# A change to a kernel

A Trainium2 kernel in Tile. Each change is traced through the code before it is run; then its result is given, and at the end why.

## The inputs

From the reference program:

~~~python
D_MODEL = 1024
BATCH = 1
SEQ = 1024
DEPTH = 1
CHUNK = 64
HEAD_DIM = 64
N_HEADS_A = 8
N_HEADS_B = 8
WIDTH_A = N_HEADS_A * HEAD_DIM
WIDTH_B = N_HEADS_B * HEAD_DIM
LEFT_CHUNKS = 8
BAND = (LEFT_CHUNKS + 1) * CHUNK
REL_CLIP = 256
N_REL = 2 * REL_CLIP + 1
SB_BLOCK = 128
D_FF = -(-8 * D_MODEL // (3 * 256)) * 256
IN_COLS = 3 * WIDTH_A + 3 * WIDTH_B + 2 * D_MODEL
DEEPNORM_ALPHA = (2 * DEPTH) ** 0.25
DEEPNORM_BETA = (8 * DEPTH) ** -0.25
LN_EPS = 1e-5
kernel_name = "hybrid_chunk_relbias_stickbreaking_deepnorm"
_drawn_inputs = setup_inputs
def setup_inputs(seed: int = 0) -> dict:
    key = jax.random.key(seed)
    ks = jax.random.split(key, 16)
    D = D_MODEL
    x = jax.random.normal(ks[0], (BATCH, SEQ, D), jnp.float32)
    w_in = jax.random.normal(ks[1], (DEPTH, D, IN_COLS), jnp.float32) * D ** -0.5
    col_scale = jnp.concatenate([
        jnp.ones((2 * WIDTH_A,)), jnp.full((WIDTH_A,), DEEPNORM_BETA),
        jnp.ones((2 * WIDTH_B,)), jnp.full((WIDTH_B,), DEEPNORM_BETA),
        jnp.ones((2 * D,))]).astype(jnp.float32)
    w_in = w_in * col_scale
    b_gate = 0.01 * jax.random.normal(ks[2], (DEPTH, 2 * D), jnp.float32)
    rel_bias = 0.1 * jax.random.normal(ks[3], (DEPTH, N_HEADS_A, N_REL), jnp.float32)
    w_proj_a = jax.random.normal(ks[4], (DEPTH, WIDTH_A, D), jnp.float32) * WIDTH_A ** -0.5
    w_proj_b = jax.random.normal(ks[5], (DEPTH, WIDTH_B, D), jnp.float32) * WIDTH_B ** -0.5
    w_out = jax.random.normal(ks[6], (DEPTH, D, D), jnp.float32) * (D ** -0.5 * DEEPNORM_BETA)
    ln1_g = 1.0 + 0.02 * jax.random.normal(ks[7], (DEPTH, D), jnp.float32)
    ln1_b = 0.02 * jax.random.normal(ks[8], (DEPTH, D), jnp.float32)
    w_ffn_in = jax.random.normal(ks[9], (DEPTH, D, 2 * D_FF), jnp.float32) * D ** -0.5
    w_ffn_out = jax.random.normal(ks[10], (DEPTH, D_FF, D), jnp.float32) * (D_FF ** -0.5 * DEEPNORM_BETA)
    ln2_g = 1.0 + 0.02 * jax.random.normal(ks[11], (DEPTH, D), jnp.float32)
    ln2_b = 0.02 * jax.random.normal(ks[12], (DEPTH, D), jnp.float32)
    return {"x": x, "w_in": w_in, "b_gate": b_gate, "rel_bias": rel_bias,
            "w_proj_a": w_proj_a, "w_proj_b": w_proj_b, "w_out": w_out,
            "ln1_g": ln1_g, "ln1_b": ln1_b, "w_ffn_in": w_ffn_in,
            "w_ffn_out": w_ffn_out, "ln2_g": ln2_g, "ln2_b": ln2_b}
def setup_inputs(seed=0):
    import zlib
    import numpy as np
    out = dict(_drawn_inputs(seed))
    spreads = {}
    factors = {'b_gate': 64.0,
     'rel_bias': 8.0,
     'w_proj_a': 3.309,
     'ln1_g': 2.749,
     'ln1_b': 2.86,
     'ln2_g': 7.991,
     'ln2_b': 8.159}
    for name, (base, spread) in spreads.items():
        noise = np.random.default_rng([zlib.crc32(name.encode()), seed]).standard_normal(out[name].shape)
        drawn = base * np.exp(spread * noise) if base else spread * noise
        out[name] = __import__('jax').numpy.asarray(drawn.astype(out[name].dtype))
    for name, factor in factors.items():
        out[name] = (out[name] * factor).astype(out[name].dtype)
    return out
~~~

## The kernel

This version passes the check below. Parts that the changes do not touch are left out, as marked.

~~~python
from contextlib import ExitStack
import numpy as np
import concourse.bacc as _bacc
import concourse.bass as bass
import concourse.tile as tile
from concourse import bass_utils, mybir
from concourse.masks import make_identity
from concourse._compat import with_exitstack
F32 = mybir.dt.float32
F32R = mybir.dt.float32r
AF = mybir.ActivationFunctionType
ALU = mybir.AluOpType
PSUM = bass.MemoryType.PSUM
DRAM = bass.MemoryType.DRAM
P = 128
S = 1024
D = 1024
KT = D // P
# ... lines 19 to 21 left out
D_FF = 2816
NF = D_FF // P
ALPHA = 2.0 ** 0.25
EPS = 1e-5
BIG = 1e30
HW = 512
LO, HI = slice(0, HW), slice(HW, 2 * HW)
# ... lines 29 to 35 left out
def hybrid_trunk_kernel(ctx: ExitStack, tc, x, xt, w_first, w_v, w_in, b_gate, rel_bias, w_proj,
                        w_out, ln1_g, ln1_b, w_ffn_in, w_ffn_out, ln2_g, ln2_b, out):
    nc = tc.nc
    cst = ctx.enter_context(tc.tile_pool(name="cst", bufs=1))
    sml = ctx.enter_context(tc.tile_pool(name="sml", bufs=4))
    ps = ctx.enter_context(tc.tile_pool(name="ps", bufs=1, space=PSUM))
    dr = ctx.enter_context(tc.tile_pool(name="dr", bufs=1, space=DRAM))
    pool = ctx.enter_context(tc.tile_pool(name="slots", bufs=1))
    def slot(tag, name, dtype=F32):
        return pool.tile([P, 1024], dtype, tag=tag, name=name, bufs=SLOTS[tag])
    turn_of = {}
    def cycle(tags, name, dtype=F32):
        turn_of[tags] = turn_of.get(tags, -1) + 1
        return slot(tags[turn_of[tags] % len(tags)], name, dtype)
    QKV = ("qs", "kh", "kl", "v")
    def bank(tag, name):
        return ps.tile([P, HW], F32, tag=tag, name=name, bufs=BANKS[tag])
    def dram(name, n):
        return [dr.tile([P, 1024], F32, name=f"{name}{i}") for i in range(n)]
    mm = nc.tensor.matmul
    tr = nc.tensor.transpose
    dma = nc.sync.dma_start
    ident = cst.tile([P, P], F32, name="ident")
    make_identity(nc, ident)
    neghalf = cst.tile([P, 1], F32, name="neghalf")
# ... lines 61 to 68 left out
    x1_dr = dram("x1_dr", 8)
    GROUPS = ((0, 5), (5, 11))
# ... lines 71 to 74 left out
    def split(dst_h, dst_l, src):
        return (nc.scalar.copy(dst_h, src),
                nc.vector.tensor_tensor(dst_l, src, dst_h.bitcast(F32), ALU.subtract))
    def mm3(acc, pairs):
        n = len(pairs)
        i = 0
        for lh, ll, rh, rl in pairs:
            mm(acc, lh, rh, start=(i == 0), stop=False)
            mm(acc, lh, rl, start=False, stop=False)
            i += 1
            mm(acc, ll, rh, start=False, stop=(i == n))
    def prep_left(W, nm, src, tag="op", raw="gt"):
# ... lines 87 to 89 left out
    def split_w(raw, nm, tag):
        h = slot(tag, f"{nm}h", F32R)
        l = slot(tag, f"{nm}l", F32R)
        split(h, l, raw)
        return h, l
    def prep_right(W, nm, src, tag, tag_a=None):
# ... lines 96 to 100 left out
        sub = ALU.subtract
# ... lines 102 to 124 left out
        for kt in range(4):
# ... lines 126 to 131 left out
    def pair_steps(nm, W, ops, c, done, xtag="mm"):
        st = {}
# ... lines 134 to 163 left out
    work = []
# ... lines 165 to 167 left out
    V_AT = 5
# ... lines 169 to 179 left out
    for kt in range(4):
# ... lines 181 to 191 left out
    for _ in range(4):
# ... lines 193 to 205 left out
        for ins in instructions:
# ... lines 207 to 212 left out
        cs = (LO, HI)[j % 2]
# ... lines 214 to 222 left out
        put = nc.vector.tensor_tensor
# ... lines 224 to 245 left out
        parts = d.rearrange("(p n) c -> n p c", n=2)
# ... lines 247 to 250 left out
        accs = {(side, half.start): bank("pv" if side and half == HI else "tr",
                                         f"plain{side}_{half.start}")
                for half in (LO, HI) for side in range(2)}
        def part(side, half, k, first, last):
            o = (k // 2 % 2) * HW + side * 2 * P + (k % 2) * P
            wh, wl = (t[:, o:o + P] for t in w0hl[k // 4])
            for n, (lw, rx) in enumerate(((wh, xh), (wh, xl), (wl, xh))):
                mm(accs[side, half.start], lw, rx[k][:, half], start=(first and n == 0),
                   stop=(last and n == 2))
# ... lines 260 to 277 left out
    def project(i):
# ... lines 279 to 286 left out
        def out_qk(side):
            scale = (-0.125 if pair < 4 else 0.125) if side == "1" else 1.0
# ... lines 289 to 300 left out
        def done(name, acc):
            if name == "21":
                nc.scalar.copy(c("21"), acc)
                out("1")
            elif name == "12":
                out("2")
        return pair_steps(f"p{i}", Wa[i], ops_x, c, done, "pv" if i == 3 else "mm")
# ... lines 308 to 310 left out
        for n, (blk, tags) in enumerate(((0, ("gt", "gt")), (3, ("gt", "kp")), (2, ("kp", "kp")))):
# ... lines 312 to 314 left out
        for n, blk in ((0, 0), (2, 2), (1, 3)):
# ... lines 316 to 320 left out
    def v_prepare(p):
        put, sub = nc.vector.tensor_tensor, ALU.subtract
        v_ops[p] = []
        for h in range(2):
            X, U, Z, Y = (v_src[n][h] for n in range(4))
            hi, lo = (slot("op", f"v{s}{p}_{h}", F32R) for s in "hl")
            src = {1: X, 2: Z, 5: X, 3: U, 4: Z}.get(p)
            if src is None:
                src = Y if p == 6 else slot("gt", f"wv1_{p}{h}")
# ... lines 330 to 338 left out
    def v_steps():
        bx, by, tiles = [None] * 4, [None] * 4, {}
# ... lines 341 to 347 left out
        def done(name, j, src):
            hi, lo = tile_of(name, j)
            split(hi, lo, src)
            br, t = int(name in ("12", "22")), j + 4 * int(name[0] == "2")
            dma(v_dr[br][:, t * 1024:(t + 1) * 1024], tiles[name, j])
        def step(p, following):
            accs = by if p in (2, 5, 3) else bx
            first = p in (1, 2, 5)
            def run():
                if following:
                    v_prepare(following)
                if first:
                    for j in range(4):
                        tag = ("mm", "mm", "sc", "sc")[j] if accs is by else ("tr", "tr", "tr", "pv")[j]
                        accs[j] = bank(tag, f"v{p}_{j}")
                for h in range(2):
                    for j in range(4):
                        for i in range(2):
                            kt = 2 * h + i
                            xh_, xl_ = (x[:, j * P:(j + 1) * P] for x in ops_x[p][kt])
                            wh, wl = (w[:, (LO, HI)[i]] for w in v_ops[p][h])
                            for n, (a, b) in enumerate(((xh_, wh), (xh_, wl), (xl_, wh))):
                                mm(accs[j], a, b, start=(first and kt == n == 0),
                                   stop=(kt == 3 and n == 2), skip_group_check=True)
                for j in range(4):
                    acc = spread(accs[j])
                    if p == 4:
                        done("21", j, acc)
                        continue
                    name = {1: "11", 2: "11", 6: "12", 3: "12", 5: "22", 7: "22"}[p]
                    raw = tile_of(name, j)[1]
                    if p in (1, 6, 5):
                        nc.scalar.copy(raw, acc)
                    else:
                        nc.vector.tensor_tensor(raw, acc, raw, ALU.add)
                        done(name, j, raw)
# ... lines 384 to 396 stand in the diff
        for j in range(first):
            steps[j][0]()
            steps[j][1]()
        then()
        for i in range(n):
            rest = steps[i][2:] if i < first else steps[i]
            for j, p in enumerate(rest):
                p()
                if i == wide:
# ... lines 406 to 411 left out
                if j == 0 and i + 1 < n and i + 1 != then_right:
                    right(i + 1)
                if j == 2 and i + 2 == then_right:
                    right(i + 2)
                if j == 1 and i + 2 < n and wide not in (i + 1, i + 2):
                    left(i + 2)
                aside(i)
            also(i)
    def begin_w(srcs, name, raw, hl, lo_eng, in_turn=False):
        r = raw(f"wr_{name}")
        srcs = srcs if isinstance(srcs, list) else [(slice(0, 1024), srcs)]
        for cs, src in srcs:
            ins = dma(r[:, cs], src)
            if in_turn:
                tc.keep_in_program_order(ins)
        def end(tied=False, rest=None):
            hi = hl(f"wh_{name}", F32R)
            lo = hl(f"wl_{name}", F32R)
            def part(cs):
                for ins in (nc.scalar.copy(hi[:, cs], r[:, cs]),
                            lo_eng.tensor_tensor(lo[:, cs], r[:, cs], hi[:, cs].bitcast(F32),
                                                 ALU.subtract)):
                    if tied:
                        tc.keep_in_program_order(ins)
            if rest is None:
                part(slice(0, 1024))
            else:
                part(LO)
                rest.append(lambda: part(HI))
            return hi, lo
# ... lines 442 to 460 stand in the diff
        take = lambda name, dtype=F32: cycle(QKV, name, dtype)
        srcs = [(cs, w_proj[2 * cc + j][:, br * HW:(br + 1) * HW])
                for j, cs in enumerate((LO, HI))]
        for d, t in zip(wp_dr[i], load_w(srcs, f"proj{i}", take, take, nc.vector)):
            dma(d, t.bitcast(F32))
    def of(tag):
        return lambda name, dtype=F32: slot(tag, name, dtype)
    def begin_gate(i, lo_eng):
        return begin_w(w_in[24 + (i % 2) * 8 + i // 2], f"g{i}", of("op"), of("op"), lo_eng)
    def gate(i, w, half_way, freed=None):
        gt = slot("gt", f"gate{i}")
        acc = [bank("mm", f"gps{i}_{hf}") for hf in range(1 if freed is None else 2)]
        def part(hf, k):
            ks = slice(k * P, (k + 1) * P)
            for j, (lw, rx) in enumerate(((w[0], xh), (w[0], xl), (w[1], xh))):
                mm(acc[hf], lw[:, ks], rx[k][:, (LO, HI)[hf]], start=(k == j == 0),
                   stop=(k == KT - 1 and j == 2))
                yield 1.0
        def take(hf):
            nc.scalar.copy(gt[:, (LO, HI)[hf]], acc[hf])
        if freed is None:
            for hf in range(2):
# ... lines 483 to 511 left out
    Wa[1]["R"] = slot("gt", "wRp1")
    dma(Wa[1]["R"], w_in[work[1][3]])
    take()
    s_sums(2)
    prep_left(Wa[3], "p3", w_in[work[3][2]], raw="kp")
    right_sums_b(Wa[1], "p1", "op")
    s_sums(3)
    def rest_of_start():
        right_sums_a(Wa[1], "p1", "op")
        for kt in range(4):
            s13_split(kt, LO, HI)
        for kt in range(4):
            s13_split(kt, HI, LO)
        prep_last(Wa[1], "p1", "kp")
    def right_or_v(i):
        if i + 1 == V_AT:
            v_load()
            v_prepare(1)
        else:
# ... lines 531 to 537 stand in the diff
        i, h = hd["i"], hd["h"]
        n = 2 * i + h
        rows = slice(h * P, (h + 1) * P)
        for key in ("qs", "kh", "kl"):
            t = hd[key] = slot(key, f"{key}{n}", F32R)
            if key == "qs":
                dma(t.bitcast(F32), q_dr[i][rows])
            else:
                src = k_dr[i][rows].rearrange("(p n) c -> p n c", n=2)
                j = ("kh", "kl").index(key)
                dma(t.bitcast(F32), src[:, j:j + 1].broadcast_to([DH, 2, S]))
        if hd["br"] == 0:
            hd["end_bias"] = rel_bias_tile(hd)
    def load_v(hd):
# ... lines 552 to 554 left out
        src = v_dr[n // 8].rearrange("p (t n c) -> p n t c", t=8, n=8)
        dma(hd["v"].bitcast(F32), src[:, n % 8])
    def scores(name, hd, b, c0, n):
        q = hd["qs"][:, b * P:(b + 1) * P]
        ksl = slice(b * P + c0, b * P + c0 + n)
        sc = bank("sc", name)
# ... lines 561 to 568 left out
    def rel_bias_tile(hd):
        head = hd["n"]
        braw = slot("kp", f"braw{head}")
        src = rel_dr[head:head + 1, 0:640]
        dma(braw[:, 0:640],
            bass.AP(tensor=src.tensor, offset=src.offset, ap=[[1, P], [1, 640]]))
        def end(tied=True):
            bias = hd["bias"] = slot("kp", f"bias{head}")
            ins = nc.scalar.activation(bias[:, 0:640], braw[:, 0:640][:, ::-1], AF.Copy, scale=-1.0)
            if tied:
                tc.keep_in_program_order(ins)
            eng = nc.vector if tied else nc.gpsimd
            eng.memset(bias[0:DH, 576:640], BIG)
            eng.memset(bias[DH:P, 0:DH], BIG)
# ... lines 583 to 587 left out
    def soft_block(hd, b, s):
# ... lines 589 to 591 left out
        st = sml.tile([P, 4], F32, name=f"st_{nm}", tag="st", bufs=8)
        cuts = [(0, 320), (320, 320)] if w == 640 else [(0, w)]
        for i, (c0, n) in enumerate(cuts):
            sc = scores(f"sc_{nm}_{i}", hd, b, c0, n)
# ... lines 596 to 601 left out
        nc.scalar.activation(s[:, 0:w], s[:, 0:w], AF.Exp, bias=st[:, m:m + 1],
                             scale=-1.0, accum_out=st[:, 2:3])
# ... lines 604 to 607 left out
    aside = []
# ... lines 609 to 614 left out
    def stick_block(hd, b, be):
# ... lines 616 to 620 left out
        c1 = max((4 - b) * P, 320)
        cuts = [(0, c1), (c1, w - c1)] if b < 4 else [(0, w)]
        for c0, n in cuts:
            sc = scores(f"sc_{nm}_{c0}", hd, b, c0, n)
# ... lines 625 to 639 left out
        q0 = 4 * g
        nm = f"{'ab'[br]}{hd['n']}_{g}"
        pv = []
# ... lines 643 to 698 left out
    def fill_all():
# ... lines 700 to 705 left out
        end = begin_proj(0, 0)
        ends = {}
# ... lines 708 to 719 left out
        for cc in range(4):
            if cc < 3:
                end = begin_proj(0, cc + 1)
            for j in range(2):
# ... lines 724 to 728 left out
                for hf, cs in enumerate((LO, HI)):
                    acc = bank("mm", f"yAps{c}_{hf}")
# ... lines 731 to 751 left out
    def begin_proj(br, cc):
        hl = [slot("op", f"wy{p}{br}_{cc}", F32R) for p in "hl"]
# ... lines 754 to 762 left out
    def begin_y(i):
        raw = slot("op", f"yraw{i}")
# ... lines 765 to 781 left out
    def fill_until(t):
        while state["t"] < t and not state["done"]:
            try:
                state["t"] += next(fill)
            except StopIteration:
                state["done"] = True
    heads = []
    for i in range(8):
        ytile = []
        def yt_of(i=i, ytile=ytile):
            if not ytile:
                ytile.append(slot("yt", f"yt{i}"))
            return ytile[0]
        for h in range(2):
            heads.append(dict(br=i // 4, h=h, n=(i % 4) * 2 + h, yt=yt_of, i=i))
    wunits, vsteps = [], []
    for hd in heads:
        for g in range(2):
            box = []
            for j in range(4):
                def unit(hd=hd, g=g, j=j, box=box):
                    if j == 0:
                        box.extend(weight_tiles(f"{'ab'[hd['br']]}{hd['n']}_{g}", g))
                    (soft_block, stick_block)[hd["br"]](hd, 4 * g + j, box[j])
# ... lines 806 to 821 stand in the diff
    nhead = 12
    goal = 0.0
    for hd in heads[:2]:
        load_qk(hd)
    heads[0]["end_bias"](False)
    load_v(heads[0])
    for si, (hd, g, st, box) in enumerate(vsteps):
        hidx, pos = si // nhead, si % nhead
        if hidx < 14 and pos == 8:
            load_qk(heads[hidx + 2])
            if hidx < 6:
                later.append([3, heads[hidx + 2]["end_bias"]])
        if pos == 4:
            if hidx < 15:
# ... lines 836 to 845 stand in the diff
        if hidx == 7 and pos in (3, 4):
            if pos == 4:
                fill_until(goal + 2)
            goal += pos - 1 + pos // 4
        elif hd["br"] == 0 and pos in (3, 5):
            goal += 4 - pos
        if hd["br"] == 0 and pos == 2:
            fill_until(goal + 0.5)
        tied = False
        while wi < min(hidx * 8 + LEAD[hd["br"]][pos], len(wunits)):
# ... lines 856 to 858 left out
        if hidx == 7 and pos == 4:
            tied = True
            fill_until(goal)
        elif tied:
# ... lines 863 to 867 left out
        if st == 0:
            steps_of[(hidx, g)] = value_steps(hd, g, box)
        turn, mult = steps_of[(hidx, g)][st]
# ... lines 871 to 876 left out
        last = goal
        goal += FILL[hidx] / nhead
        fill_until(0.5 * (last + goal))
        if early and g == 0:
            pend.pop(0)()
        pend.append(mult)
        wait = hd["br"] == 0 and st == LAG
        while len(pend) > LAG + wait:
            pend.pop(0)()
        fill_until(goal)
# ... lines 887 to 927 stand in the diff
            if n < 6:
                next_w = begin_proj(1, (2, 1, 0)[n // 2])()
        gB = slot("kp", f"gB{c}")
        dma(gB, g_dr[2 * c + 1])
        squash(gB, c, 1)
        if c in kept:
            mA = kept[c]
        else:
            mA = slot("op", f"mA{c}")
            dma(mA, m_dr[c])
        for hf, cs in enumerate((LO, HI)):
            acc = bank(("sc", "mm")[hf], f"yBps{c}_{hf}")
            mm3(acc, [(w[0][:, ks], w[1][:, ks], yh[4 + k][:, cs], yl[4 + k][:, cs])
                      for k, ks in ((k, slice((c % 2) * HW + k * P, (c % 2) * HW + (k + 1) * P))
                                    for k in range(4))])
# ... lines 943 to 995 stand in the diff
        for kt in kts:
            tps = []
            for k in (kt, kt + 4):
                tp = bank("tr", f"x1ps{hf}_{k}")
                for j in range(4):
                    ins = tr(tp[:, j * P:(j + 1) * P],
                             acc_t[4 * hf + j][:, k * P:(k + 1) * P], ident)
                    if j == k == 0:
                        tc.keep_in_program_order(ins)
                tps.append(tp)
            if hf == 0:
                raw = slot("op", f"x1raw{kt}")
                for i in range(2):
                    o = slot("xt", f"x1A1{i}_{kt}", F32R)
                    part = raw[:, (LO, HI)[i]]
                    nc.scalar.copy(part, tps[i])
                    split(o[:, LO], o[:, HI], part)
                    ops_1[1 + i].append((o[:, LO], o[:, HI]))
                x1raw.append(raw)
            else:
                low = slot("kp", f"x1low{kt}")
                for i, (o, to) in enumerate(((cycle(QKV, f"x1A21_{kt}", F32R), ops_21),
                                             (slot("pt", f"x1A22_{kt}", F32R), ops_1[4]))):
                    part = low[:, (LO, HI)[i]]
                    nc.scalar.copy(part, tps[i])
                    split(o[:, LO], o[:, HI], part)
                    to.append((o[:, LO], o[:, HI]))
# ... lines 1023 to 1029 stand in the diff
            split(h, l, src)
            ops_1[pa].append((h[:, LO], l[:, LO]))
            ops_1[pb].append((h[:, HI], l[:, HI]))
        for kt in range(4):
            raw, low = x1raw[kt], x1low[kt]
            put(low[:, HI], low[:, LO], low[:, HI], ALU.add)
            put(low[:, LO], raw[:, LO], low[:, LO], sub)
            put(raw[:, LO], low[:, HI], raw[:, LO], sub)
            put(raw[:, HI], raw[:, HI], raw[:, LO], sub)
            split_two(raw, 6, 3, ("xt",), kt)
        for kt in range(4):
            split_two(x1low[kt], 7, 5, QKV, kt)
    g1 = bcast(ln1_g, slot("kp", "ln1g"))
    b1 = bcast(ln1_b, slot("kp", "ln1b"))
    Wf = [dict() for _ in range(NF)]
    def left_f(f):
        prep_left(Wf[f], f"f{f}", w_ffn_in[f], "bw" if f == 2 else "op")
    def right_f(f):
        prep_right(Wf[f], f"f{f}", w_ffn_in[NF + f], "bw")
        if f > 1:
            prep_last(Wf[f], f"f{f}", "op")
    def plain_half(half, x1, between=lambda: None):
        accs = []
        for key, tag in (("hl", "mm"), ("hr", "sc")):
            accs.append(bank(tag, f"plain{key}_{half.start}f"))
            wh, wl = Wf[0][key]
# ... lines 1056 to 1065 left out
    def up_steps(f):
# ... lines 1067 to 1075 left out
        def done(name, acc):
            if name == "11":
                nc.scalar.activation(c("11"), c("11"), AF.Silu)
            elif name == "12":
                nc.vector.tensor_tensor(c("12"), c("12"), c("11"), ALU.mult)
            elif name == "21":
                h = tl["h"]
                nc.scalar.activation(h[:, HI], acc, AF.Silu)
                nc.vector.tensor_tensor(h[:, HI], h[:, HI], c("22"), ALU.mult)
                h_tiles[f] = h
                if f % 2:
                    pieces.extend(left_sums(f // 2))
        return pair_steps(f"f{f}", Wf[f], ops_1, c, done, "pv" if f == 2 else "mm")
    h_tiles, pieces = {}, []
    def left_sums(q):
        g = next(g for g, (q0, q1) in enumerate(GROUPS) if q0 <= q < q1)
        i = q - GROUPS[g][0]
        a, b = h_tiles.pop(2 * q), h_tiles.pop(2 * q + 1)
        def out(p, src):
            def piece():
                o = slot("pt" if q == NF // 2 - 1 else "op", f"sl{q}_{p}", F32R)
                split(o[:, LO], o[:, HI], src)
                dma(s_dr[g][p][:, i * 1024:(i + 1) * 1024], o.bitcast(F32))
            return piece
        def put(dst, in0, in1, op):
            return lambda: nc.vector.tensor_tensor(dst, in0, in1, op)
        a_lo, a_hi, b_lo, b_hi = a[:, LO], a[:, HI], b[:, LO], b[:, HI]
        return [out(1, a_lo), out(4, b_hi),
                put(b_hi, a_hi, b_hi, ALU.add), put(a_hi, a_lo, a_hi, ALU.subtract),
                out(5, b_hi), put(a_lo, b_hi, a_lo, ALU.subtract), out(2, b_lo),
                out(7, a_hi), put(b_lo, b_lo, a_lo, ALU.subtract), out(6, a_lo), out(3, b_lo)]
    def next_piece(i):
        if pieces:
            pieces.pop(0)()
    taken = []
    def take_in(tt, cs, acc, scale=ALPHA):
        t = acc_t[tt][:, cs]
# ... lines 1113 to 1185 stand in the diff
        first_h.extend(slot("yt", n) for n in ("gt0", "h0"))
    plain_half(LO, ops_1[1] + ops_1[2], second_half)
    prep_last(Wf[1], "f1", "op")
    run_pairs([up_steps(f) for f in range(1, NF)], lambda i: left_f(i + 1) if i > 1 else None,
              lambda i: right_f(i + 1), first=2, aside=next_piece, then=plain_rest)
    acc_t = [slot("op", f"x1_{tt}") for tt in range(8)]
    raw_tags = ((("gt",) * 3 + ("kp",) * 2, ("kp",) * 2 + ("bw",) * 3),
                (("yt",) * 3 + ("pt",) * 3, ("gt",) * 3 + ("kp",) * 3))
    RIGHT = (QKV * 2 + ("bw",) * 2, ("bw",) * 9 + QKV * 2)
    steps = [(g, p) for g in range(len(GROUPS)) for p in ORDER]
    END = len(steps) - 1
    raw, lefts, rights = {}, {}, {}
    def load_acc(tts):
        for tt in tts:
            dma(acc_t[tt], x1_dr[tt])
    def load_right(g, side):
        q0 = GROUPS[g][0]
        raw[g, side] = [slot(tag, f"wd{side}_{q0 + i}") for i, tag in enumerate(raw_tags[g][side])]
        for i, t in enumerate(raw[g, side]):
            dma(t, w_ffn_out[q0 + i, side])
# ... lines 1206 to 1210 left out
    def right_piece(s, i):
        g, p = steps[s]
        sub, put = ALU.subtract, nc.vector.tensor_tensor
# ... lines 1214 to 1222 left out
        t, cs = {1: (L, LO), 2: (L, HI), 5: (L, LO), 3: (R, HI), 6: (R, HI), 7: (R, LO),
                 4: (L, HI)}[p]
# ... lines 1225 to 1231 left out
        for _ in range(min(n, len(todo))):
            todo.pop(0)()
    def take_down(g, p, t, acc, cs, dst):
# ... lines 1235 to 1237 left out
        else:
            nc.vector.tensor_tensor(t[:, dst], acc[:, cs], t[:, dst], ALU.add)
    bx, by = [None] * 4, [None] * 4
    def accumulate(s, j, cuts=((0, HW),), between=lambda: None):
        g, p = steps[s]
        n = GROUPS[g][1] - GROUPS[g][0]
        accs = by if p in (2, 5, 3) else bx
        fresh = p in (1, 2, 5)
        if fresh:
            accs[j] = bank(("tr", "tr", "tr", "pv")[j] if accs is by
                           else ("mm", "mm", "sc", "sc")[j], f"d{p}_{g}_{j}")
        t = acc_t[j + 4 * (p in (5, 7, 4))]
        acc = accs[j]
        for c0, c1 in cuts:
            if c0:
                between()
                acc, fresh = bank("tr", "dlast"), True
            part = acc[:, 0:c1 - c0]
            for i in range(n):
                lh, ll = (lefts[s][i][:, c + j * P:c + (j + 1) * P] for c in (0, HW))
                wh, wl = (rights[s][i][:, c + c0:c + c1] for c in (0, HW))
                for k, (a, b) in enumerate(((lh, wh), (lh, wl), (ll, wh))):
                    mm(part, a, b, start=(fresh and i == k == 0),
# ... lines 1261 to 1289 stand in the diff
        piece()
    load_acc(range(4))
    load_left(1)
    load_right(0, 1)
    norm2 = []
    for s, (g, p) in enumerate(steps[:END - 1]):
        if s == 0:
            load_acc(range(4, 8))
        load_left(s + 2)
        if g == 0 and p in (6, 7):
            load_right(1, int(p == 7))
        if s == END - 4:
            norm2 = [bcast(src, slot(tag, f"ln2{n}"))
                     for src, tag, n in ((ln2_g, "pt", "g"), (ln2_b, "kp", "b"))]
        todo = prepare(s + 1)
        for j in range(4):
            accumulate(s, j)
            emit(todo, -(-len(todo) // (4 - j)))
# ... lines 1308 to 1339 stand in the diff
def layout(inputs):
    arr = {n: np.asarray(a)[0] for n, a in inputs.items()}
    x = arr["x"][::-1]
    w_in = granules(arr["w_in"])
# ... lines 1344 to 1350 stand in the diff
        x=x, xt=x_halves,
        w_first=w_first.transpose(1, 0, 2, 3).reshape(4, P, HW), w_v=w_v, w_in=w_in,
# ... lines 1353 to 1359 stand in the diff
def kernel(**inputs):
    arrs = layout(inputs)
    nc = _bacc.Bacc("TRN2", target_bir_lowering=False, num_devices=1,
                     dynamic_dma_scratch_size=1024)
    ap = {n: nc.dram_tensor(f"in_{n}_dram", a.shape, mybir.dt.from_np(a.dtype),
                            kind="ExternalInput").ap() for n, a in arrs.items()}
    o = nc.dram_tensor("out_0_dram", (1, S, D), F32, kind="ExternalOutput").ap()
    with tile.TileContext(nc) as tc:
        hybrid_trunk_kernel(tc, **ap, out=o[0])
# ... lines 1369 to 1371 left out
~~~

## The check

Each version is built for the chip and then run in the instruction-level simulator with its race detector on. The run must end, and the outputs must be finite and agree with the reference within bounds. A version can fail by a data race, a semaphore race, a deadlock, NaN or inf, wrong values, a read of memory that it has not written, or a refusal by the build. The simulator fills memory that was never written with NaN and refuses most reads of bytes that still belong to an earlier tile. Tile gives a tile its slot at its first write; tiles of one tag take their slots in the order in which the code first writes them, while other ready work may be reordered; a deadlock over slots is found when the kernel is built.

## Change 1, to the kernel above

~~~diff
--- before.py
+++ after.py
@@ -384,13 +384,15 @@
             return run
         order = (1, 2, 6, 5, 7, 3, 4)
         return [step(p, q) for p, q in zip(order, order[1:] + (None,))]
+    WO_AT, PROJ_AT = (6, 8, 10, 12), (5, 7, 9, 11)
     def aside_work(i):
         if i == 2:
             small_inputs()
-        if i in (2, 6):
-            sum_wo(i // 6)
-        if i >= len(work) - 9:
-            store_proj(i - len(work) + 9)
+        if i in PROJ_AT:
+            for j in range(2):
+                store_proj(2 * PROJ_AT.index(i) + j)
+        if i + 1 in WO_AT:
+            parts.extend(sum_wo(WO_AT.index(i + 1)))
     def run_pairs(steps, left, right, also=lambda i: None, first=2, aside=lambda i: None,
                   then=lambda: None, wide=None, then_right=None):
         n = len(steps)
@@ -442,19 +444,26 @@
         return end
     def load_w(*args):
         return begin_w(*args)()
-    wt_dr = {n: dram(f"wt_dr{n}_", 2) for n in ("t1", "t2", "t3", "t4")}
-    wo_src = {n: [w_out[b, j] for j in range(2)] for b, n in enumerate(("11", "12", "21", "22"))}
-    def sum_wo(j):
-        put, sub = nc.vector.tensor_tensor, ALU.subtract
-        x_, y_, z_, u_ = (cycle(QKV, f"wo{n}r{j}") for n in ("11", "12", "21", "22"))
-        for t, n in ((x_, "11"), (y_, "12"), (u_, "22"), (z_, "21")):
-            dma(t, wo_src[n][j])
-        put(x_, y_, x_, sub)
-        put(y_, u_, y_, sub)
-        put(u_, u_, x_, sub)
-        put(z_, z_, u_, sub)
-        for t, n in ((x_, "t1"), (y_, "t3"), (u_, "t2"), (z_, "t4")):
-            dma(wt_dr[n][j], t)
+    wo_dr = {p: dram(f"wo_dr{p}_", 4) for p in range(1, 8)}
+    parts = []
+    def next_part(i):
+        if parts:
+            parts.pop(0)()
+    def sum_wo(kt):
+        xy, zu = (cycle(("qs", "kh"), f"wo{n}r{kt}") for n in ("xy", "zu"))
+        dma(xy, w_out[kt + 4])
+        dma(zu, w_out[kt])
+        x_, y_, z_, u_ = (t[:, cs] for t in (xy, zu) for cs in (LO, HI))
+        def out(p, src, dst=None, in0=None, in1=None):
+            def part():
+                if dst is not None:
+                    nc.vector.tensor_tensor(dst, in0, in1, ALU.subtract)
+                o = cycle(("kl", "v"), f"wo{p}_{kt}", F32R)
+                split(o[:, LO], o[:, HI], src)
+                dma(wo_dr[p][kt], o.bitcast(F32))
+            return part
+        return [out(3, u_), out(1, x_), out(5, x_, x_, y_, x_), out(7, y_, y_, u_, y_),
+                out(6, u_, u_, u_, x_), out(2, z_), out(4, z_, z_, z_, u_)]
     wp_dr = [dram(f"wp_dr{i}_", 2) for i in range(8)]
     def store_proj(i):
         br, cc = divmod(i, 4)
@@ -531,7 +540,8 @@
             right(i + 1)
     run_pairs([v_steps() if i == V_AT else project(i) for i in range(1, len(work))],
               lambda i: left(i + 1) if i > 2 else left_again(3) if i == 2 else None,
-              right_or_v, first=3, then=rest_of_start, also=aside_work, wide=V_AT - 1, then_right=2)
+              right_or_v, first=3, then=rest_of_start, also=aside_work, aside=next_part,
+              wide=V_AT - 1, then_right=2)
     first_gate = 2 * N_GATE
     first_w = begin_gate(first_gate, nc.vector)()
     def load_qk(hd):
@@ -806,16 +816,6 @@
                 wunits.append(unit)
             for st in range(8 - 4 * g):
                 vsteps.append((hd, g, st, box))
-    wo = {}
-    def begin_wo(name, raws, tag):
-        ends = [begin_w((wt_dr if name in wt_dr else wo_src)[name][j], f"o{name}_{j}", of(raw),
-                        of(tag), nc.vector, True) for j, raw in enumerate(raws)]
-        def end():
-            wo[name] = [end_j(True) for end_j in ends]
-        return end
-    def wo_op(name, kt):
-        cs = (LO, HI)[kt % 2]
-        return tuple(t[:, cs] for t in wo[name][kt // 2])
     wi = 0
     pend = []
     steps_of = {}
@@ -836,10 +836,6 @@
                 load_v(heads[hidx + 1])
             else:
                 next_w = begin_proj(1, 3)()
-                end_11, end_21 = (begin_wo(name, raws, "xt")
-                                  for name, raws in (("11", ("qs", "kh")), ("21", ("kl", "v"))))
-        if hidx == 15 and pos == 10:
-            end_11()
         early = hd["br"] == 0 and st == LAG - 1 and len(pend) == LAG
         if early and g == 1:
             pend.pop(0)()
@@ -887,41 +883,35 @@
     for m_ in pend:
         m_()
     fill_until(1e9)
-    m_high = [None] * 8
-    raw_22 = slot("pt", "m22")
-    m_first = [slot(tag, f"m1_{kt}", F32R) for kt, tag in enumerate(("yt", "yt", "yt", "pt"))]
-    m_ab = [[None] * 4 for _ in range(2)]
-    acc_t = []
-    def quarter(q):
-        return slice(q * 2 * P, (q + 1) * 2 * P)
-    def m_sums(kt, a, b):
-        put, sub = nc.vector.tensor_tensor, ALU.subtract
-        g, (q0, q1, q2, q3) = m_first[kt], (quarter(q) for q in range(4))
-        split(g[:, q2], g[:, q3], b[:, q0])
-        nc.scalar.copy(raw_22[:, quarter(kt)], b[:, q1])
-        put(b[:, q1], a[:, q1], b[:, q1], ALU.add)
-        put(a[:, q1], a[:, q0], a[:, q1], sub)
-        put(a[:, q0], b[:, q1], a[:, q0], sub)
-        put(b[:, q0], b[:, q0], a[:, q0], sub)
-        for n, t in enumerate((a, b)):
-            o = m_ab[n][kt] = slot("bw", f"m{'ab'[n]}_{kt}", F32R)
-            split(o[:, LO], o[:, HI], t[:, LO])
+    acc_t, m_raw = [], {}
+    m_ops = {p: [None] * 4 for p in range(1, 8)}
+    wo = {}
+    OUT = (1, 2, 5, 3, 6, 7, 4)
     def more_acc(tag):
         tt = len(acc_t)
         acc_t.append(slot(tag, f"acc{tt}"))
         dma(acc_t[tt], x[tt * P:(tt + 1) * P, :])
-    def m_op(p, kt):
-        if p in (1, 2):
-            q = 0 if p == 1 else 2
-            return m_first[kt][:, quarter(q)], m_first[kt][:, quarter(q + 1)]
-        if p == 4:
-            return tuple(t[:, quarter(kt)] for t in ops_22)
-        o, q = {6: (m_ab[0], 0), 7: (m_ab[0], 1), 3: (m_ab[1], 0), 5: (m_ab[1], 1)}[p]
-        return o[kt][:, quarter(q)], o[kt][:, quarter(q + 2)]
-    m_raw = {}
-    def high(c):
-        t = m_high[c] = cycle(QKV, f"mo{c}", F32R)
-        split(t[:, LO], t[:, HI], m_raw[c][:, HI])
+    def load_wo(p):
+        wo[p] = [slot("xt", f"wo{p}_{kt}", F32R) for kt in range(4)]
+        for t, d in zip(wo[p], wo_dr[p]):
+            wo["last"] = dma(t.bitcast(F32), d)
+    def m_split(p, kt, src):
+        o = {5: lambda *a: slot("bw", *a), 4: lambda *a: slot("pt", *a)}.get(
+            p, lambda *a: cycle(QKV, *a))(f"m{p}_{kt}", F32R)
+        split(o[:, LO], o[:, HI], src)
+        m_ops[p][kt] = o
+    put, sub = nc.vector.tensor_tensor, ALU.subtract
+    def m_sums(kt):
+        a, b = m_raw[kt + 4], m_raw[kt]
+        m_split(4, kt, b[:, HI])
+        put(b[:, HI], a[:, HI], b[:, HI], ALU.add)
+        m_split(5, kt, b[:, HI])
+        put(a[:, HI], a[:, LO], a[:, HI], sub)
+    def m_sums_3(kt):
+        a, b = m_raw[kt + 4], m_raw[kt]
+        put(a[:, LO], b[:, HI], a[:, LO], sub)
+        put(b[:, LO], b[:, LO], a[:, LO], sub)
+        m_split(3, kt, b[:, LO])
     for n, c in enumerate((6, 7, 5, 4, 2, 3, 1, 0)):
         if n % 2 == 0:
             w = next_w
@@ -943,53 +933,42 @@
             nc.vector.tensor_tensor(gB[:, cs], acc, gB[:, cs], ALU.mult)
             nc.vector.tensor_tensor(mA[:, cs], gB[:, cs], mA[:, cs], ALU.add)
         m_raw[c] = mA
-        if c < 4:
-            m_sums(c, m_raw[c + 4], mA)
-            if n > 4:
-                high(last_c)
-            last_c = c
-        else:
-            g = m_first[c - 4]
-            split(g[:, quarter(0)], g[:, quarter(1)], mA[:, quarter(0)])
-            high(c)
-        if n == 0:
-            end_21()
+        m_split(1 if c > 3 else 2, c % 4, mA[:, LO])
+        if n > 4:
+            m_sums(last_c)
+        last_c = c
+        if n == 1:
+            load_wo(1)
         elif n == 3:
-            more_acc("pt")
-            more_acc("pt")
+            load_wo(2)
         elif n == 6:
-            end_t2 = begin_wo("t2", ("gt", "gt"), "op")
-    end_t2()
-    end_t1 = begin_wo("t1", ("gt", "bw"), "op")
-    end_t3 = begin_wo("t3", ("gt", "gt"), "op")
-    ops_22 = [slot("xt", f"m22{q}", F32R) for q in "hl"]
-    split(*ops_22, raw_22)
-    more_acc("pt")
+            for _ in range(4):
+                more_acc("bw")
     def bcast(src, t):
         dma(t, bass.AP(tensor=src.tensor, offset=src.offset, ap=[[0, P], [1, D]]))
         return t
-    def layer_norm(t, g, b, name, quick, done=lambda cs: None, n_st=2, cuts=(LO, HI),
-                   late_low=False):
-        st = sml.tile([P, 24], F32, name=f"bn_{name}", tag="bn")
-        mv = sml.tile([P, 3], F32, name=f"mv_{name}", tag="mv")
-        w = D // n_st
-        for j in range(n_st):
-            at = (j + late_low * n_st // 2) % n_st * w
-            nc.vector.bn_stats(st[:, 6 * j:6 * j + 6], t[:, at:at + w])
-            if j == 0:
-                nc.vector.tensor_scalar(st[:, 2:3], st[:, 2:3], EPS * D, None, ALU.add)
-        nc.vector.bn_aggr(mv[:, 0:2], st[:, 0:6 * n_st])
+    marks = {}
+    def mark(name, n, t):
+        if name not in marks:
+            marks[name] = sml.tile([P, 24], F32, name=f"bn{name}", tag="bn")
+        st = marks[name]
+        nc.vector.bn_stats(st[:, 6 * n:6 * n + 6], t)
+        if n == 0:
+            nc.vector.tensor_scalar(st[:, 2:3], st[:, 2:3], EPS * D, None, ALU.add)
+    def finish(name, n, t, g, b, lone, done, cuts=(slice(0, D),)):
+        mv = sml.tile([P, 3], F32, name=f"mv{name}", tag="mv")
+        nc.vector.bn_aggr(mv[:, 0:2], marks[name][:, 0:6 * n])
         nc.gpsimd.tensor_tensor(mv[:, 2:3], mv[:, 1:2], neghalf, ALU.pow)
-        nc.vector.scalar_tensor_tensor(t, t, mv[:, 0:1], g, ALU.subtract, ALU.mult)
-        if quick:
-            for cs in cuts:
+        for cs in cuts:
+            nc.vector.scalar_tensor_tensor(t[:, cs], t[:, cs], mv[:, 0:1], g[:, cs],
+                                           ALU.subtract, ALU.mult)
+            if lone:
                 nc.vector.scalar_tensor_tensor(t[:, cs], t[:, cs], mv[:, 2:3], b[:, cs],
                                                ALU.mult, ALU.add)
-                done(cs)
-        else:
-            nc.scalar.activation(t, t, AF.Copy, scale=mv[:, 2:3])
-            nc.gpsimd.tensor_tensor(t, t, b, ALU.add)
-            done(slice(0, D))
+            else:
+                nc.scalar.activation(t[:, cs], t[:, cs], AF.Copy, scale=mv[:, 2:3])
+                nc.gpsimd.tensor_tensor(t[:, cs], t[:, cs], b[:, cs], ALU.add)
+            done(cs)
     ops_1 = {p: [] for p in range(1, 8)}
     x1raw, x1low, ops_21 = [], [], []
     def x1_operands(hf, acc_t, kts=range(4)):
@@ -1023,7 +1002,6 @@
                 x1low.append(low)
         if hf == 0:
             return
-        put, sub = nc.vector.tensor_tensor, ALU.subtract
         def split_two(src, pa, pb, tags, kt):
             h = cycle(tags, f"x1S{pa}{pb}h_{kt}", F32R)
             l = cycle(tags, f"x1S{pa}{pb}l_{kt}", F32R)
@@ -1113,73 +1091,61 @@
         taken[:] = [nc.vector.scalar_tensor_tensor(t, t, scale, acc, ALU.mult, ALU.add)]
         tc.keep_in_program_order(taken[0])
     def norm_1(tt):
-        layer_norm(acc_t[tt], g1, b1, f"1_{tt}", True, cuts=(slice(0, D),))
-        dma(x1_dr[tt], acc_t[tt])
-    bx, by = {}, {}
-    for p in (1, 2, 6, 5, 7, 3, 4):
+        finish(f"1_{tt}", 2, acc_t[tt], g1, b1, True, lambda cs: dma(x1_dr[tt], acc_t[tt]))
+    bx, by = [None] * 4, [None] * 4
+    def project_out(p, j):
+        accs = by if p in (2, 5, 3) else bx
         first = p in (1, 2, 5)
-        name = {1: "11", 2: "21", 3: "22", 4: "t4", 5: "t1", 6: "t2", 7: "t3"}[p]
-        t0, cs, scale = {1: (0, LO, ALPHA), 2: (0, LO, 1.0), 6: (0, HI, ALPHA), 5: (2, HI, ALPHA),
-                         3: (0, HI, 1.0), 7: (2, HI, 1.0), 4: (2, LO, ALPHA)}[p]
-        for j in range(2):
-            accs = by if p in (2, 5, 3) else bx
-            if first:
-                accs[j] = bank({1: "mm", 2: "sc", 5: "tr"}[p], f"ops{p}_{j}")
-            for kt in range(4):
-                lh, ll = (t[:, j * P:(j + 1) * P] for t in m_op(p, kt))
-                wh, wl = wo_op(name, kt)
-                for n, (a, b) in enumerate(((lh, wh), (lh, wl), (ll, wh))):
-                    mm(accs[j], a, b, start=(first and kt == n == 0), stop=(kt == 3 and n == 2),
-                       skip_group_check=True)
-            take_in(t0 + j, cs, accs[j], scale)
-            if p in (3, 4):
-                norm_1(t0 + j)
-        if p == 1:
-            high(last_c)
-            end_t1()
-            end_22 = begin_wo("22", ("gt", "bw"), "xt")
+        if first:
+            accs[j] = bank(("tr", "tr", "tr", "pv")[j] if accs is by
+                           else ("mm", "mm", "sc", "sc")[j], f"ops{p}_{j}")
+        for kt in range(4):
+            lh, ll = (m_ops[p][kt][:, c + j * P:c + (j + 1) * P] for c in (0, HW))
+            wh, wl = (wo[p][kt][:, cs] for cs in (LO, HI))
+            for n, (a, b) in enumerate(((lh, wh), (lh, wl), (ll, wh))):
+                mm(accs[j], a, b, start=(first and kt == n == 0), stop=(kt == 3 and n == 2),
+                   skip_group_check=not first)
+        tt, cs = j + 4 * (p in (5, 7, 4)), (LO, HI)[p in (5, 7, 3, 6)]
+        take_in(tt, cs, accs[j], 1.0 if p in (2, 6, 7) else ALPHA)
+        if p in (6, 4):
+            mark(f"1_{tt}", 1, acc_t[tt][:, cs])
+            norm_1(tt)
+        elif p in (2, 7):
+            mark(f"1_{tt}", 0, acc_t[tt][:, cs])
+    def start_of_ffn():
+        with tc.issue_after(wo["last"].ins):
+            left_f(0)
+            R0 = slot("gt", "wRf0")
+            dma(R0, w_ffn_in[NF])
+            Wf[0]["hr"] = split_w(R0, "wrf0", "bw")
+            left_f(1)
+    for p in OUT[:5]:
+        todo = {1: [lambda: m_sums(last_c), lambda: load_wo(5)], 5: [lambda: load_wo(6)],
+                2: [lambda: load_wo(3)] + [lambda kt=kt: m_sums_3(kt) for kt in range(2)],
+                3: [lambda: load_wo(7)],
+                6: [lambda: load_wo(4)]}[p]
+        if p == 5:
+            todo += [lambda kt=kt: m_sums_3(kt) for kt in (2, 3)]
+        elif p in (3, 6):
+            half = LO if p == 3 else HI
+            todo += [lambda kt=kt: m_split(6 if p == 3 else 7, kt, m_raw[kt + 4][:, half])
+                     for kt in range(4)]
         elif p == 2:
-            more_acc("pt")
-        elif p == 6:
-            end_t3()
-            end_t4 = begin_wo("t4", ("gt", "gt"), "op")
-        elif p == 5:
-            end_22()
-            end_12 = begin_wo("12", ("gt", "bw"), "xt")
             for _ in range(3):
                 more_acc("yt")
-        elif p == 7:
-            end_t4()
-        elif p == 3:
             more_acc("bw")
-    end_12()
-    for hf, cs in enumerate((LO, HI)):
-        for tt in range(4, 8):
-            acc = bank(("sc", "mm")[tt > 5], f"ops{tt}_{hf}")
-            o = (tt - 4) * P
-            pairs = []
-            for blk in range(2):
-                for kt in range(4):
-                    t = m_high[(kt + 4, kt)[blk]]
-                    pairs.append((t[:, o:o + P], t[:, HW + o:HW + o + P],
-                                  *wo_op(f"{blk + 1}{hf + 1}", kt)))
-            mm3(acc, pairs)
-            take_in(tt, cs, acc)
-            if hf == 0 and tt == 4:
-                with tc.issue_after(taken[0].ins):
-                    left_f(0)
-                    R0 = slot("gt", "wRf0")
-                    dma(R0, w_ffn_in[NF])
-                    Wf[0]["hr"] = split_w(R0, "wrf0", "bw")
-                    left_f(1)
-                    right_f(1)
-            if hf == 1:
-                norm_1(tt)
-                if tt < 6:
-                    x1_operands(0, acc_t, ((1, 2), (3,))[tt - 4])
-        if hf == 0:
-            left_f(2)
-            x1_operands(0, acc_t, (0,))
+        for j in range(4):
+            project_out(p, j)
+            for _ in range(-(-len(todo) // (4 - j))):
+                todo.pop(0)()
+    for n, (p, j) in enumerate(((7, 0), (7, 1), (4, 0), (7, 2), (4, 1), (7, 3), (4, 2), (4, 3))):
+        project_out(p, j)
+        if n == 0:
+            start_of_ffn()
+        elif n > 3:
+            x1_operands(0, acc_t, (n - 4,))
+    right_f(1)
+    left_f(2)
     first_h = []
     def second_half():
         x1_operands(1, acc_t)
@@ -1261,29 +1227,12 @@
                        stop=(i == n - 1 and k == 2), skip_group_check=not fresh)
             o = HW * (p in (5, 7, 3, 6))
             take_down(g, p, t, acc, slice(0, c1 - c0), slice(o + c0, o + c1))
-    marks = {}
-    def mark(tt, n, c0, c1):
-        if tt not in marks:
-            marks[tt] = sml.tile([P, 24], F32, name=f"bn2_{tt}", tag="bn")
-        nc.vector.bn_stats(marks[tt][:, 6 * n:6 * n + 6], acc_t[tt][:, c0:c1])
-        if n == 0:
-            nc.vector.tensor_scalar(marks[tt][:, 2:3], marks[tt][:, 2:3], EPS * D, None, ALU.add)
-    def finish(tt, n, lone):
-        t, (g2, b2) = acc_t[tt], norm2
-        mv = sml.tile([P, 3], F32, name=f"mv2_{tt}", tag="mv")
-        nc.vector.bn_aggr(mv[:, 0:2], marks[tt][:, 0:6 * n])
-        nc.gpsimd.tensor_tensor(mv[:, 2:3], mv[:, 1:2], neghalf, ALU.pow)
-        rows = out[tt * P:(tt + 1) * P]
-        for cs in (LO, HI) if tt == 7 else (slice(0, D),):
-            nc.vector.scalar_tensor_tensor(t[:, cs], t[:, cs], mv[:, 0:1], g2[:, cs],
-                                           ALU.subtract, ALU.mult)
-            if lone:
-                nc.vector.scalar_tensor_tensor(t[:, cs], t[:, cs], mv[:, 2:3], b2[:, cs],
-                                               ALU.mult, ALU.add)
-            else:
-                nc.scalar.activation(t[:, cs], t[:, cs], AF.Copy, scale=mv[:, 2:3])
-                nc.gpsimd.tensor_tensor(t[:, cs], t[:, cs], b2[:, cs], ALU.add)
-            dma(rows[:, cs], t[:, cs])
+    def mark_2(tt, n, c0, c1):
+        mark(f"2_{tt}", n, acc_t[tt][:, c0:c1])
+    def norm_2(tt, n, lone):
+        finish(f"2_{tt}", n, acc_t[tt], *norm2, lone,
+               lambda cs: dma(out[tt * P:(tt + 1) * P, cs], acc_t[tt][:, cs]),
+               (LO, HI) if tt == 7 else (slice(0, D),))
     load_right(0, 0)
     load_left(0)
     for piece in prepare(0):
@@ -1308,32 +1257,32 @@
             if 0 < s < 4:
                 next_piece(0)
             if s == END - 2:
-                mark(j, 0, 0, HW)
-                mark(j, 1, HW, D)
-                finish(j, 2, False)
+                mark_2(j, 0, 0, HW)
+                mark_2(j, 1, HW, D)
+                norm_2(j, 2, False)
     todo = prepare(END)
     emit(todo, 3)
     for turn, j in ((0, 0), (0, 1), (1, 0), (0, 2), (1, 1), (0, 3), (1, 2), (1, 3)):
         last = turn and j == 3
         tt = j + 4
         if last:
-            accumulate(END, j, ((0, 256), (256, HW)), lambda: mark(tt, 2, 0, 256))
-            mark(tt, 3, 256, HW)
+            accumulate(END, j, ((0, 256), (256, HW)), lambda: mark_2(tt, 2, 0, 256))
+            mark_2(tt, 3, 256, HW)
         else:
             accumulate(END - 1 + turn, j)
         if not turn:
             emit(todo, 3)
             if j == 3:
                 take_down(1, 4, acc_t[tt], bx[j], slice(256, HW), slice(256, HW))
-                mark(tt, 0, HW, HW + 256)
-                mark(tt, 1, HW + 256, D)
+                mark_2(tt, 0, HW, HW + 256)
+                mark_2(tt, 1, HW + 256, D)
             else:
-                mark(tt, 0, HW, D)
+                mark_2(tt, 0, HW, D)
         elif last:
-            finish(tt, 4, True)
+            norm_2(tt, 4, True)
         else:
-            mark(tt, 1, 0, HW)
-            finish(tt, 2, j > 0)
+            mark_2(tt, 1, 0, HW)
+            norm_2(tt, 2, j > 0)
 def granules(w):
     k, n = w.shape[0] // P, w.shape[1] // P
     return np.ascontiguousarray(w.reshape(k, P, n, P).transpose(2, 1, 0, 3).reshape(n, P, k * P))
@@ -1344,7 +1293,6 @@
     w_first = np.stack([w_in[n].reshape(P, 4, 2 * P) for n in (0, 4)], axis=2)
     w_v = np.stack([arr["w_in"][:, c:c + HW] for c in (1024, 2560)], axis=1)
     w_v = w_v.reshape(2, 2, 2, P, 2, HW).transpose(0, 4, 1, 3, 2, 5).reshape(4, 2, P, 1024)
-    w_out = arr["w_out"].reshape(2, 2, 2, P, 2, HW)[::-1].transpose(0, 4, 1, 3, 2, 5)
     w_ffn_out = arr["w_ffn_out"].reshape(NF // 2, 2, P, 2, HW).transpose(0, 3, 2, 1, 4)
     x_halves = x.T.reshape(KT, P, 2, HW).transpose(2, 0, 1, 3)
     arrs = dict(
@@ -1353,7 +1301,7 @@
         b_gate=arr["b_gate"].reshape(16, P).T,
         rel_bias=arr["rel_bias"],
         w_proj=granules(np.concatenate([arr["w_proj_a"], arr["w_proj_b"]])),
-        w_out=w_out.reshape(4, 2, P, 2 * HW), ln1_g=arr["ln1_g"], ln1_b=arr["ln1_b"],
+        w_out=arr["w_out"].reshape(KT, P, D), ln1_g=arr["ln1_g"], ln1_b=arr["ln1_b"],
         w_ffn_in=granules(arr["w_ffn_in"]), w_ffn_out=w_ffn_out.reshape(NF // 2, 2, P, 2 * HW),
         ln2_g=arr["ln2_g"], ln2_b=arr["ln2_b"])
     return {n: np.ascontiguousarray(a) for n, a in arrs.items()}
~~~

### Trace

1. The hunks in order.
- `aside_work`: fixed indices `PROJ_AT`, `WO_AT`; two `store_proj` calls per index; deferred `parts`.
- `sum_wo`, `wo_dr`: 28 DRAM tiles of split W_out operands; tags qs/kh (raw) and kl/v (output).
- First `run_pairs`: gains `aside=next_part`.
- `begin_wo`/`wo_op`, and `end_11`/`end_21` at head 15: removed.
- M operands: `m_ops`, `m_split`, `m_sums`, `m_sums_3`, `load_wo`; tags QKV, bw, pt, xt.
- Branch-B loop: new splits, loads of wo1 and wo2, four accumulators in bw.
- `mark`/`finish` replace `layer_norm`, tags bn and mv.
- `x1_operands`: uses the outer `put, sub`.
- `project_out` over all eight row tiles, banks mm/sc and tr/pv; `start_of_ffn`.
- Second norm renamed to `mark_2`/`norm_2`.
- `layout`: `w_out` becomes (8, 128, 1024).

2. Is the product algebra right? With a = `m_raw[kt+4]` and b = `m_raw[kt]`: A11 = a LO, A21 = a HI, A12 = b LO, A22 = b HI. `w_out[kt+4]` gives x, y = B11, B12; `w_out[kt]` gives z, u = B21, B22. This agrees with the old `[::-1]` on the K halves.
Parts run in order 3, 1, 5, 7, 6, 2, 4. u and x are stored raw; then x = y−x (T1), y = u−y (T3), u = u−T1 (T2); z raw; z = z−T2 (minus the usual T4). u is saved for 3 before 6 overwrites it, and z for 2 before 4 does.

3. The left operands. `m_split(1 if c > 3 else 2, ...)` takes A11 or A12 as each chunk finishes. `m_sums` takes A22 (4), forms S1 = A21+A22 (5), then a HI = A11−A21 (S3). `m_sums_3` forms a LO = S1−A11 (S2) and b LO = A12−S2 (S4, product 3). Later splits take a LO for 6 and a HI for 7. No half is overwritten before its last raw use.

4. The sums. bx carries P1, then P1+P6, then +P7, then +P4; by is P2, then fresh P5, then P5+P3.
C11 gets P1 and P2. C12 gets P5+P3 and P1+P6. C22 gets P5 and P1+P6+P7. C21 gets the whole bx. That is Winograd's form with P4 negated.
ALPHA is applied at 1, 5, 3 and 4, the first touch of each quarter, and 1.0 at 2, 6 and 7. Every quarter gets the residual once.

5. Are operands ready when used? `last_c` is 2, 3, 1 at n = 5, 6, 7, and the first item of product 1's `todo` does 0. So all of `m_ops[5]` and `m_ops[4]` exist before product 5. `m_sums_3` runs for 0, 1 in product 2 and 2, 3 in product 5, before product 3. The 6 splits come in product 3, the 7 splits in product 6. `-(-len(todo) // (4 - j))` empties each list at j = 3, so late-bound `p` and `half` in the lambdas are still right.

6. xt slots. The loads go 1, 2, 5, 3, 6, 7, 4, four tiles each. The 8+8 tiles that `x1_operands` keeps imply 16 slots. wo6 then waits for product 1's matmuls, wo7 for 2's, wo4 for 5's; each was issued earlier. `x1_operands(0, ...)` needs eight, those of wo3 and wo6, both finished before product 7. No wait points forward.

7. QKV slots. Products 1 and 2 hold eight tiles, any four consecutive turns covering each tag once. The old `m_high` also held eight, so two per tag exist. Product 3's tiles take over 1's, 6's take 2's, 7's take 3's, each after the older matmuls in program order.

8. bw. m5 is four tiles, acc0–3 four, acc7 one: nine. `RIGHT` names bw nine times in one group, though that alone does not give the slot count, and SLOTS is left out. Up to n = 6 the old code wrote six (`m_ab`) and the new writes two m5 plus four acc, also six. With nine slots it fits; `wrf0` then follows m5, read last in product 5, and `right_f(1)` follows acc0–3, read last in x1 transposes issued before it. What remains, acc7 with the FFN operands, is the old residue.

9. op. `m_raw` now lives until products 3 to 7 are split; its tiles outside `kept` share op with those for w. Could `dma(mA, ...)` block for ever? The w tiles free on matmuls that do not read mA; mA enters only at the final add. So a short wait at worst. Any tile in `kept` has a tag on unseen lines, and its longer life there cannot be traced; a tag shared with yt or bw would be the risk.

10. PSUM. bx holds two mm and two sc banks from product 1 to 4; by uses three tr and one pv, refilled at 5 after `take_in` of 2. The transposes in the last loop use tr, idle after product 3. `plain_half` asks for mm and sc after product 4. The first group in each bank starts with `start`, and continued groups use `skip_group_check=True`. The Trainium skill's PSUM page says a matmul without the first flag adds where bits are set and that reads leave the bits alone; no other group enters these banks meanwhile. Copying out between groups is a synchronised read.

11. Norm statistics. `mark` n = 0 comes at 2 (LO) or 7 (HI), n = 1 at 6 or 4, and `bn_aggr` reads 12 written columns. The epsilon goes into one record, as before. bn has four slots: names 1_0 to 1_3 live from 2 to 6; 1_4 first appears at (7, 0), after all four were aggregated. Names with the 2_ prefix do not collide. `finish(..., *norm2, lone, ...)` lines up positionally, and the cuts for tt = 7 match.

12. Are all `wo_dr` and `wp_dr` written? The old `i >= len(work) - 9` gave eight store indices ending at the last step. The new ones are 5, 7, 9, 11, two each: i = 11 must exist. The last parts are added by `also(11)`, after that step's asides, so step 12 must pop seven. `work` and `pair_steps` are on left-out lines; 13 steps would put the old first store at 5, which fits `PROJ_AT[0]`. Seven products per step would drain exactly seven parts. No printed line contradicts this, but it is not proved.

13. Slots in that phase: xy and zu sit in qs and kh from i = 5. Their readers pop during i = 6, before `store_proj` at 7 cycles QKV again. Outputs in kl/v are freed by their stores. Nothing waits on later code.

14. Names. Outer `parts` is not clobbered: `parts = d.rearrange` is indented inside a function. `put` and `sub` are bound before `x1_operands` runs. `wo["last"].ins` is a DMA, set by `load_wo(4)` before `start_of_ffn`. The `wo` operands are F32R tiles filled through `bitcast(F32)`, as in `load_qk`, with data rounded by `split` before the store.
acc4–7 load before product 2's matmuls, ahead of first use at 5. norm_1 of 0–3 precedes their transposes. `norm_1(7)` precedes `second_half`.

15. Weighing. The algebra, the ordering and the slot takeovers close. The riskiest new access is `load_wo` reading the last `wo_dr[p][3]`, closed only if step 12 of the first loop drains `parts`, through `aside=next_part`. Second is the longer life of `kept` tiles, where a deadlock would be the form of failure. No printed line shows a fault, so a pass is the forecast.

Verdict before the run: it passes the check (chance of passing: 77 in 100).

### Result

The version passed the check.

## Why change 1 passed

A near version deadlocked:

~~~text
DeadlockException: Deadlock detected!
Tile waf1h_7811 (needed by I-7813, InstTensorCopy from kernel.py::76) is waiting for a slot of tag 'bw' of pool 'slots' (bufs=9); all of that tag's slots are held by acc0_7157, acc1_7159, acc2_7161, acc3_7163, acc7_7431, wbf1h_7806, wbf1l_7807, wrf0h_7789, wrf0l_7790.
Tile wLf3_8365 (needed by I-8366, InstDMACopy from kernel.py::88) is waiting for a slot of tag 'gt' of pool 'slots' (bufs=3); all of that tag's slots are held by wLf2_8019, wRf1_7799, wRf2_8332.
If the tiles on a line above must be live at the same time, raise bufs= for their tag or give some of them another tag.
  line 1314, in kernel: with tile.TileContext(nc) as tc:
~~~

From that version to this one:

~~~diff
--- before.py
+++ after.py
@@ -941,7 +941,8 @@
             load_wo(1)
         elif n == 3:
+            load_wo(2)
+        elif n == 6:
             for _ in range(4):
                 more_acc("bw")
-            load_wo(2)
     def bcast(src, t):
         dma(t, bass.AP(tensor=src.tensor, offset=src.offset, ap=[[0, P], [1, D]]))
@@ -1110,5 +1111,5 @@
             mark(f"1_{tt}", 1, acc_t[tt][:, cs])
             norm_1(tt)
-        elif p in (3, 7):
+        elif p in (2, 7):
             mark(f"1_{tt}", 0, acc_t[tt][:, cs])
     def start_of_ffn():
@@ -1119,5 +1120,4 @@
             Wf[0]["hr"] = split_w(R0, "wrf0", "bw")
             left_f(1)
-            right_f(1)
     for p in OUT[:5]:
         todo = {1: [lambda: m_sums(last_c), lambda: load_wo(5)], 5: [lambda: load_wo(6)],
@@ -1145,4 +1145,5 @@
         elif n > 3:
             x1_operands(0, acc_t, (n - 4,))
+    right_f(1)
     left_f(2)
     first_h = []
~~~

The easiest place to break was tag `bw`. `start_of_ffn()` runs after `project_out(7, 0)`, while acc0 to acc3 are still needed by `x1_operands(0, acc_t, (n - 4,))` at n = 4 to 7, and acc7 by the later `second_half`.

The message gives bufs=9 and its holders: four accumulators, acc7, wrf0h, wrf0l, wbf1h and wbf1l, nine tiles. The near version called `right_f(1)` inside `start_of_ffn`, so waf1h was requested before the transposes that end acc0 to acc3 had been written. The gt line fits: wRf1 is still held, with wLf2 and wRf2, likely because its readers wait behind waf1h.

The passing version puts `right_f(1)` after the loop, following all four `x1_operands` calls. The four slots can then free, so waf1h finds one; the message shows that wbf1h and wbf1l had slots even while acc0 to acc3 were held. The diff also moves the four `more_acc("bw")` calls from n = 3 to n = 6, but in either place acc0 to acc3 are holders when waf1h is requested.

The rule comes from the message and the slot rule stated in the check: a tile gets a slot at its first write, and a full tag must have a holder able to finish. Which edge held the transposes behind waf1h is not printed; likely it is program order kept on an engine the split also uses.

The near version also marked at `p in (3, 7)`, where product 3 has `cs` = HI before product 6 completes it; LO was never measured. That would have given wrong statistics, but the build stopped at the deadlock before any run.

On a chip. No chip run of this version is shown, and a pass in the simulator leaves that open.

The trace in hindsight. The forecast was right. Step 8 is inexact in a detail: it lets all of `right_f(1)` follow acc0–3, while the message shows wbf1h and wbf1l holding slots beside acc0 to acc3, so only waf1 needed theirs. Step 8 decided it: "`right_f(1)` follows acc0–3, read last in x1 transposes issued before it" is exactly the order that the near version lacked. Its nine is confirmed by bufs=9, which it could only infer from `RIGHT`.

Step 11 placed the marks at 2 and 7, which the near version had wrong.

The pass settles step 12's doubt: i = 11 exists and step 12 drains `parts`. It also settles the `kept` doubt of step 9. Steps 9 and 12 rested on left-out lines, and step 6's 16 xt slots were inferred. Step 15 ranked `load_wo` riskiest, while the near version failed in `bw` when it was built.

To carry over. When long-lived accumulators move into a tag that later operands also use, count its holders at each new first write, and check that the last readers of the tiles to be released are written before it, or at least are not held behind it.
